# Final layer norm reworked: all eight token tiles resident in the weight ring, statistics batched by halves, gain multiply split between two engines

A Trainium2 kernel in raw Bass, reviewed for correctness before it was run.

## The reference

~~~python
import math
import jax, jax.numpy as jnp
from jax import lax
import numpy as np
D_MODEL = 1024
BATCH = 1
SEQ = 1024
DEPTH = 1
CHUNK = 64
Q_BLOCK = 128
ATTN_WIDTH = D_MODEL // 2
POOL_WIDTH = D_MODEL - ATTN_WIDTH
DIFF_HEAD_DIM = 64
N_ATTN_HEADS = ATTN_WIDTH // (2 * DIFF_HEAD_DIM)
POOL_WINDOWS = (2, 4, 8, 16)
N_POOL_GROUPS = len(POOL_WINDOWS)
POOL_GROUP = POOL_WIDTH // N_POOL_GROUPS
IN_COLS = 3 * ATTN_WIDTH + POOL_WIDTH
N_BUCKETS = 32
MAX_DISTANCE = 128
N_EXPERTS = 32
TOP_K = 4
D_FF = D_MODEL
SWIGLU_LIMIT = 7.0
SWIGLU_ALPHA = 1.702
EXPERT_BLOCK = 128
DEEPNORM_ALPHA = (2.0 * DEPTH) ** 0.25
DEEPNORM_BETA = (8.0 * DEPTH) ** -0.25
LN_EPS = 1e-5
kernel_name = "hybrid_diffattn_pool_moe_deepnorm_adaln"
def layer_norm(x, g=None, b=None, eps=LN_EPS):
    xf = x.astype(jnp.float32)
    mu = jnp.mean(xf, axis=-1, keepdims=True)
    var = jnp.mean(jnp.square(xf - mu), axis=-1, keepdims=True)
    y = (xf - mu) * lax.rsqrt(var + eps)
    if g is not None:
        y = y * g.astype(jnp.float32) + b.astype(jnp.float32)
    return y.astype(x.dtype)
def rms_norm(x, g, eps=LN_EPS):
    xf = x.astype(jnp.float32)
    y = xf * lax.rsqrt(jnp.mean(jnp.square(xf), axis=-1, keepdims=True) + eps)
    return (y * g.astype(jnp.float32)).astype(x.dtype)
def modulate(h, shift, scale):
    return h * (1.0 + scale[:, None, :]) + shift[:, None, :]
def t5_bucket(rel):
    nb = N_BUCKETS // 2
    ret = (rel > 0).astype(jnp.int32) * nb
    n = jnp.abs(rel)
    max_exact = nb // 2
    nf = jnp.maximum(n, 1).astype(jnp.float32)
    large = max_exact + (jnp.log(nf / max_exact) / math.log(MAX_DISTANCE / max_exact)
                         * (nb - max_exact)).astype(jnp.int32)
    large = jnp.minimum(large, nb - 1)
    return ret + jnp.where(n < max_exact, n, large)
def diff_attention(q, k, v, lam, rel_bias):
    S = q.shape[1]
    scale = DIFF_HEAD_DIM ** -0.5
    neg = jnp.finfo(jnp.float32).min
    outs = []
    for i in range(S // Q_BLOCK):
        q0 = i * Q_BLOCK
        kend = q0 + Q_BLOCK
        qb = q[:, q0:kend]
        kb = k[:, :kend]
        vb = v[:, :kend]
        s = jnp.einsum('bqhmd,bkhmd->bhmqk', qb, kb).astype(jnp.float32) * scale
        qpos = q0 + jnp.arange(Q_BLOCK, dtype=jnp.int32)
        kpos = jnp.arange(kend, dtype=jnp.int32)
        bias = rel_bias.astype(jnp.float32)[t5_bucket(kpos[None, :] - qpos[:, None])]
        bias = jnp.transpose(bias, (2, 0, 1))
        mask = (kpos[None, :] // CHUNK) <= (qpos[:, None] // CHUNK)
        s = jnp.where(mask, s + bias[None, :, None], neg)
        p = jax.nn.softmax(s, axis=-1)
        a = p[:, :, 0] - lam * p[:, :, 1]
        outs.append(jnp.einsum('bhqk,bkhe->bqhe', a.astype(vb.dtype), vb))
    return jnp.concatenate(outs, axis=1)
def pool_mixer(u, w_pool, b_pool, pool_scale):
    B, S, C = u.shape
    uf = u.astype(jnp.float32)
    cs = jnp.concatenate([jnp.zeros((B, 1, C), jnp.float32), jnp.cumsum(uf, axis=1)], axis=1)
    t = jnp.arange(S, dtype=jnp.int32)
    groups = []
    for g, w in enumerate(POOL_WINDOWS):
        lo_c, hi_c = g * POOL_GROUP, (g + 1) * POOL_GROUP
        lo = jnp.maximum(t + 1 - w, 0)
        win_sum = cs[:, 1:, lo_c:hi_c] - cs[:, lo, lo_c:hi_c]
        cnt = jnp.minimum(t + 1, w).astype(jnp.float32)[None, :, None]
        groups.append(win_sum / cnt - uf[..., lo_c:hi_c])
    pooled = jnp.stack(groups, axis=2).astype(u.dtype)
    y = jnp.einsum('bsgc,gcd->bsgd', pooled, w_pool) + b_pool
    return y.reshape(B, S, C) * pool_scale
def moe_ffn(h, w_router, b_router, w_gate_up, b_gate_up, w_down, b_down):
    N, D = h.shape
    logits = (h @ w_router + b_router).astype(jnp.float32)
    top_v, top_i = lax.top_k(logits, TOP_K)
    gates = jax.nn.softmax(top_v, axis=-1)
    NK = N * TOP_K
    flat_e = top_i.reshape(-1).astype(jnp.int32)
    flat_tok = jnp.arange(NK, dtype=jnp.int32) // TOP_K
    flat_g = gates.reshape(-1)
    order = jnp.argsort(flat_e)
    sorted_e = flat_e[order]
    sorted_tok = flat_tok[order]
    sorted_g = flat_g[order]
    counts = jnp.bincount(flat_e, length=N_EXPERTS).astype(jnp.int32)
    padded = ((counts + EXPERT_BLOCK - 1) // EXPERT_BLOCK) * EXPERT_BLOCK
    pad_end = jnp.cumsum(padded)
    pad_start = pad_end - padded
    start = jnp.cumsum(counts) - counts
    rank = jnp.arange(NK, dtype=jnp.int32) - start[sorted_e]
    dest = pad_start[sorted_e] + rank
    n_blocks = -(-NK // EXPERT_BLOCK) + N_EXPERTS
    P = n_blocks * EXPERT_BLOCK
    row_tok = jnp.full((P,), N, jnp.int32).at[dest].set(sorted_tok)
    h_pad = jnp.concatenate([h, jnp.zeros((1, D), h.dtype)], axis=0)[row_tok]
    h_pad = h_pad.reshape(n_blocks, EXPERT_BLOCK, D)
    block_e = jnp.searchsorted(pad_end, jnp.arange(n_blocks, dtype=jnp.int32) * EXPERT_BLOCK, side='right')
    block_e = jnp.minimum(block_e, N_EXPERTS - 1).astype(jnp.int32)
    def expert_block(args):
        xb, e = args
        hgu = xb @ w_gate_up[e] + b_gate_up[e]
        gate = jnp.minimum(hgu[:, :D_FF], SWIGLU_LIMIT)
        up = jnp.clip(hgu[:, D_FF:], -SWIGLU_LIMIT, SWIGLU_LIMIT)
        act = (up + 1.0) * (gate * jax.nn.sigmoid(SWIGLU_ALPHA * gate))
        return act @ w_down[e] + b_down[e]
    y_pad = lax.map(expert_block, (h_pad, block_e)).reshape(P, D)
    y_sorted = y_pad[dest] * sorted_g[:, None].astype(y_pad.dtype)
    return jax.ops.segment_sum(y_sorted, sorted_tok, num_segments=N)
def setup_inputs(seed: int = 0) -> dict:
    key = jax.random.key(seed)
    ks = jax.random.split(key, 26)
    f32 = jnp.float32
    nrm = lambda k, shape, s: jax.random.normal(k, shape, f32) * s
    D, L, E, H = D_MODEL, DEPTH, N_EXPERTS, N_ATTN_HEADS
    return {
        "x": nrm(ks[0], (BATCH, SEQ, D), 1.0),
        "c": nrm(ks[1], (BATCH, D), 1.0),
        "w_ada": nrm(ks[2], (L, D, 6 * D), 0.5 * D ** -0.5),
        "b_ada": nrm(ks[3], (L, 6 * D), 0.01),
        "w_in": nrm(ks[4], (L, D, IN_COLS), D ** -0.5),
        "lambda_q1": nrm(ks[5], (L, DIFF_HEAD_DIM), 0.1),
        "lambda_k1": nrm(ks[6], (L, DIFF_HEAD_DIM), 0.1),
        "lambda_q2": nrm(ks[7], (L, DIFF_HEAD_DIM), 0.1),
        "lambda_k2": nrm(ks[8], (L, DIFF_HEAD_DIM), 0.1),
        "subln_g": 1.0 + nrm(ks[9], (L, 2 * DIFF_HEAD_DIM), 0.1),
        "rel_bias": nrm(ks[10], (N_BUCKETS, H), 0.5),
        "w_pool": nrm(ks[11], (L, N_POOL_GROUPS, POOL_GROUP, POOL_GROUP), POOL_GROUP ** -0.5),
        "b_pool": nrm(ks[12], (L, N_POOL_GROUPS, POOL_GROUP), 0.01),
        "pool_scale": 1.0 + nrm(ks[13], (L, POOL_WIDTH), 0.1),
        "w_out": nrm(ks[14], (L, D, D), D ** -0.5 * DEEPNORM_BETA),
        "ln1_g": 1.0 + nrm(ks[15], (L, D), 0.1),
        "ln1_b": nrm(ks[16], (L, D), 0.01),
        "w_router": nrm(ks[17], (L, D, E), D ** -0.5),
        "b_router": nrm(ks[18], (L, E), 0.01),
        "w_gate_up": nrm(ks[19], (L, E, D, 2 * D_FF), D ** -0.5),
        "b_gate_up": nrm(ks[20], (L, E, 2 * D_FF), 0.01),
        "w_down": nrm(ks[21], (L, E, D_FF, D), D_FF ** -0.5 * DEEPNORM_BETA),
        "b_down": nrm(ks[22], (L, E, D), 0.01),
        "ln2_g": 1.0 + nrm(ks[23], (L, D), 0.1),
        "ln2_b": nrm(ks[24], (L, D), 0.01),
    }
def reference(x, c, w_ada, b_ada, w_in, lambda_q1, lambda_k1, lambda_q2, lambda_k2, subln_g,
              rel_bias, w_pool, b_pool, pool_scale, w_out, ln1_g, ln1_b, w_router, b_router,
              w_gate_up, b_gate_up, w_down, b_down, ln2_g, ln2_b):
    B, S, D = x.shape
    A = ATTN_WIDTH
    cond = jax.nn.silu(c)
    for l in range(DEPTH):
        mod = cond @ w_ada[l] + b_ada[l]
        sh1, sc1, g1, sh2, sc2, g2 = jnp.split(mod, 6, axis=-1)
        h = modulate(layer_norm(x), sh1, sc1)
        proj = h @ w_in[l]
        q = proj[..., :A].reshape(B, S, N_ATTN_HEADS, 2, DIFF_HEAD_DIM)
        k = proj[..., A:2 * A].reshape(B, S, N_ATTN_HEADS, 2, DIFF_HEAD_DIM)
        v = proj[..., 2 * A:3 * A].reshape(B, S, N_ATTN_HEADS, 2 * DIFF_HEAD_DIM)
        u = proj[..., 3 * A:]
        lam_init = 0.8 - 0.6 * math.exp(-0.3 * l)
        lam = (jnp.exp(jnp.sum(lambda_q1[l].astype(jnp.float32) * lambda_k1[l].astype(jnp.float32)))
               - jnp.exp(jnp.sum(lambda_q2[l].astype(jnp.float32) * lambda_k2[l].astype(jnp.float32)))
               + lam_init)
        o = diff_attention(q, k, v, lam, rel_bias)
        o = rms_norm(o, subln_g[l]) * (1.0 - lam_init)
        p = pool_mixer(u, w_pool[l], b_pool[l], pool_scale[l])
        mix = jnp.concatenate([o.reshape(B, S, A), p], axis=-1) @ w_out[l]
        x = layer_norm(DEEPNORM_ALPHA * x + g1[:, None, :] * mix, ln1_g[l], ln1_b[l])
        h2 = modulate(layer_norm(x), sh2, sc2)
        y = moe_ffn(h2.reshape(B * S, D), w_router[l], b_router[l], w_gate_up[l], b_gate_up[l],
                    w_down[l], b_down[l]).reshape(B, S, D)
        x = layer_norm(DEEPNORM_ALPHA * x + g2[:, None, :] * y, ln2_g[l], ln2_b[l])
    return x
_drawn_inputs = setup_inputs
def setup_inputs(seed=0):
    import zlib
    import numpy as np
    out = dict(_drawn_inputs(seed))
    spreads = {}
    factors = {'b_ada': 6.403,
     'lambda_q1': 200.0,
     'lambda_k1': 8.0,
     'lambda_q2': 8.0,
     'lambda_k2': 8.0,
     'subln_g': 5.283,
     'rel_bias': 4.17,
     'b_pool': 8.0,
     'pool_scale': 5.219,
     'ln1_b': 4.928,
     'b_router': 25.421,
     'b_gate_up': 54.578,
     'b_down': 39.984,
     'ln2_b': 5.711}
    for name, (base, spread) in spreads.items():
        noise = np.random.default_rng([zlib.crc32(name.encode()), seed]).standard_normal(out[name].shape)
        drawn = base * np.exp(spread * noise) if base else spread * noise
        out[name] = __import__('jax').numpy.asarray(drawn.astype(out[name].dtype))
    for name, factor in factors.items():
        out[name] = (out[name] * factor).astype(out[name].dtype)
    return out
~~~

## The kernel before

This version passed the check below.

Parts that the change does not touch are left out, as marked.

~~~python
from contextlib import ExitStack
import concourse.bass as bass
from concourse import mybir
ALU = mybir.AluOpType
ACT = mybir.ActivationFunctionType
F32 = mybir.dt.float32
BF16 = mybir.dt.bfloat16
I32 = mybir.dt.int32
U32 = mybir.dt.uint32
AX = mybir.AxisListType.X
P = 128
D = 1024
S = 1024
KT = D // P
TT = S // P
HEADS = 4
HD = 64
WINDOWS = (2, 4, 8, 16)
PAD = max(WINDOWS)
E = 32
TOPK = 4
SLOTS = 1024
GROUP = 384
WIDTHS = tuple(range(P, GROUP + 1, 32))
MAX_GROUPS = 42
X_PER_BANK = {1: 4, 2: 2, 3: 1}
STEPS_HEAD = 56
GT = 48
CHUNK = 8 * 512
ALPHA = 2.0 ** 0.25
EPS = 1e-5
LIMIT = 7.0
SIG = 1.702
LAM_INIT = 0.2
MASKED = -1.0e30
NEAR = 2 * P
REL = 3 * P
def build(nc, x, cols_in, rows_in, lnrows, rel_bias, bucket_hot, w_ada, w_head, w_u, w_pool,
          w_out, w_router, w_gu, w_dn, b_moe, out):
    bias_dram = nc.dram_tensor("bias_dram", [HEADS, REL], F32, kind="Internal").ap()
    h2_dram = nc.dram_tensor("h2_dram", [2 * S, D], F32, kind="Internal").ap()
    acc_dram = nc.dram_tensor("acc_dram", [2 * S, D], F32, kind="Internal").ap()
    slot_dram = nc.dram_tensor("slot_dram", [E * SLOTS + P, 2], I32, kind="Internal").ap()
    with ExitStack() as ctx:
        def sb(name, shape, dt=F32):
            return ctx.enter_context(nc.sbuf_tensor(name, shape, dt))
        def sem(name):
            return ctx.enter_context(nc.semaphore(name))
        ring = sb("ring", [P, 6, CHUNK])
        xarea = sb("xarea", [P, TT * D])
        harea = sb("harea", [P, KT * S])
        rows = sb("rows", [P, 5, D])
        near = sb("near", [P, HEADS, NEAR])
        ubuf = sb("ubuf", [P, 3, PAD + S])
        cols = sb("cols", [P, 41])
        vecs = sb("vecs", [P, E + 4 * HD])
        ident = sb("ident", [P, P])
        tri = sb("tri", [P, P], BF16)
        ones = sb("ones", [P, P], BF16)
        wpool = sb("wpool", [P, 4, P])
        wrout = sb("wrout", [P, KT, E])
        relb = sb("relb", [E, HEADS])
        silu = sb("silu", [P, 2, KT])
        cedge = sb("cedge", [P, PAD])
        lamv = sb("lamv", [P, 2, HD])
        iog = sb("iog", [1, GT])
        mod = sb("mod", [P, 24])
        st = sb("st", [P, 4, 6])
        mv = sb("mv", [P, 2])
        ln = sb("ln", [P, 4])
        lam = sb("lam", [P, 6])
        sm = sb("sm", [P, 2, 4])
        ss = sb("ss", [P, 3, TT * HEADS])
        cnt16 = sb("cnt16", [P, 2, PAD])
        top = sb("top", [P, TT, 8])
        topi = sb("topi", [P, TT, 8], U32)
        topf = sb("topf", [P, TT, TOPK])
        gsum = sb("gsum", [P, 3, TT])
        gate = sb("gate", [P, TT, TOPK])
        iote = sb("iote", [P, 2, E])
        maskb = sb("maskb", [P, TT, E], BF16)
        dest = sb("dest", [P, TT * TOPK])
        desti = sb("desti", [P, TT * TOPK], I32)
        entry = sb("entry", [P, TT, TOPK, 2], I32)
        tokid = sb("tokid", [P, TT], I32)
        gtab = sb("gtab", [1, 7 * GT], I32)
        code_in = sb("code_in", [P, 3, 2], I32)
        code_mid = sb("code_mid", [P, 3, 2], I32)
        code_out = sb("code_out", [P, 3, 2], I32)
        bex = sb("bex", [P, 24])
        bdg = sb("bdg", [P, 8])
        ps = ctx.enter_context(nc.psum_tensor("ps", [P, 8, 512], F32))
        def bank(b, n=1):
            return ps[:, b:b + n, :].rearrange("p b n -> p (b n)")
        X = xarea[:].rearrange("p (t d) -> p t d", t=TT)
        hT = harea[:].rearrange("p (k s) -> p k s", k=KT)
        whead = ring[:, 1, 0:KT * 384].rearrange("p (k n) -> p k n", k=KT)
        wu = ring[:, 0, :].rearrange("p (k n) -> p k n", k=KT)
        adac = [ring[:, i, :].rearrange("p (k n) -> p k n", k=KT) for i in range(4)]
        att = ring[:, 2:4, :].rearrange("p a n -> p (a n)")
        qT = att[:, 0:1024]
        kT = att[:, 1024:2048]
        vv = att[:, 2048:3072]
        pr = att[:, 3072:7168].rearrange("p (a m s) -> p a m s", a=2, m=2)
        aT = att[:, 7168:8192]
        mixT = ring[:, 4:6, :].rearrange("p a n -> p (a n)").rearrange("p (k s) -> p k s", k=KT)
        xh = mixT
        hot = ubuf[0:E, 0, 0:REL]
# ... lines 109 to 111 left out
        silu_wide = ubuf[:].rearrange("p i n -> p (i n)")[:, 0:KT * P].rearrange("p (k m) -> p k m", k=KT)
        wout = [ring[:, i, :].rearrange("p (k n) -> p k n", k=KT) for i in range(2)]
        oall = rows[:, 0:4, :].rearrange("p a n -> p (a n)").rearrange("p (q h e) -> p q h e", q=TT, h=HEADS)
        tmp = ring[:, 2:4, :].rearrange("p a n -> p (a n)").rearrange("p (i d) -> p i d", i=8)
        r1, x1, ax, xn, h2 = (tmp[:, i, :] for i in range(5))
        h2T = tmp[:, 5, :].rearrange("p (k s) -> p k s", k=KT)
        hotk = rows[:, 0, :].rearrange("p (j e) -> p j e", e=E)
        logits = rows[:, 2, 0:TT * E].rearrange("p (t e) -> p t e", e=E)
        mask = rows[:, 2, TT * E:2 * TT * E].rearrange("p (t e) -> p t e", e=E)
        hotr = rows[:, 1, :].rearrange("p (j e) -> p j e", e=E)
        slotpat = near[:].rearrange("p h n -> p (h n)").bitcast(I32)
        xg = xarea[:, 0:3 * D].rearrange("p (b d) -> p b d", b=3)
        ysb = xarea[:, 3 * D:6 * D].rearrange("p (b d) -> p b d", b=3)
        xT = harea[:, 0:KT * GROUP].rearrange("p (k n) -> p k n", k=KT)
        actT = harea[:, KT * GROUP:2 * KT * GROUP].rearrange("p (k n) -> p k n", k=KT)
        yT = harea[:, 6144:6144 + 2 * GROUP].rearrange("p (i n) -> p i n", i=2)
        et = xarea[:, 6 * D:6 * D + 4 * GROUP].rearrange("p (i n) -> p i n", i=4)
        eg = et[:, 0:2, :]
        eu = et[:, 2:4, :]
        es = ubuf[:].rearrange("p i n -> p (i n)")[:, 0:4 * GROUP].rearrange("p (i n) -> p i n", i=4)
        esig = es[:, 0:2, :]
        eprod = es[:, 2:4, :]
        wslot = [ring[:, i, :].rearrange("p (k n) -> p k n", k=KT) for i in range(6)]
        zeros = xarea[:, 6 * D:8 * D]
        cols_loaded = sem("cols_loaded")
        small_loaded = sem("small_loaded")
        x_loaded = [sem(f"x_loaded{i}") for i in range(2)]
        ada_loaded = [sem(f"ada_loaded{i}") for i in range(4)]
        wu_loaded = sem("wu_loaded")
        head_loaded = sem("head_loaded")
        wout_loaded = sem("wout_loaded")
        rows_loaded = sem("rows_loaded")
        consts = sem("consts")
        pool_step = sem("pool_step")
        dve_step = sem("dve_step")
        act_step = sem("act_step")
        sig_ready = sem("sig_ready")
        silu_ready = sem("silu_ready")
        brow_psum = sem("brow_psum")
        brow_ready = sem("brow_ready")
        brow_stored = sem("brow_stored")
        near_loaded = sem("near_loaded")
        flip_psum = sem("flip_psum")
        near_ready = sem("near_ready")
        ada_psum = sem("ada_psum")
        mod_ready = sem("mod_ready")
        var_ready = sem("var_ready")
        root_ready = sem("root_ready")
        norm_ready = sem("norm_ready")
        xh_ready = sem("xh_ready")
        h_psum = sem("h_psum")
# ... lines 163 to 219 left out
        esig_ready = sem("esig_ready")
        act_ready = sem("act_ready")
        dn_psum = sem("dn_psum")
        yT_ready = sem("yT_ready")
        bdg_ready = sem("bdg_ready")
        xt_psum = sem("xt_psum")
        xt_ready = sem("xt_ready")
        yt_psum = sem("yt_psum")
        y_ready = sem("y_ready")
        codes_loaded = sem("codes_loaded")
        codes_held = sem("codes_held")
        codes_moved = sem("codes_moved")
        gathered = sem("gathered")
        scattered = sem("scattered")
        x_here = sem("x_here")
        y_added = sem("y_added")
        pool_waited = sem("pool_waited")
        experts_done = sem("experts_done")
        sp_waited = sem("sp_waited")
        pe_left = sem("pe_left")
        acc_loaded = [sem(f"acc_loaded{i}") for i in range(2)]
        fn_ready = sem("fn_ready")
        fg_ready = sem("fg_ready")
        out_ready = sem("out_ready")
        out_stored = [sem(f"out_stored{i}") for i in range(2)]
        block = ctx.enter_context(nc.Block())
        @block.sync
        def _(sp):
            sp.dma_start(cols[:], cols_in).then_inc(cols_loaded, 16)
            for hf in range(2):
                sp.dma_start(X[:, 4 * hf:4 * hf + 4, :],
                             x[hf * 512:hf * 512 + 512, :].rearrange("(t p) d -> p t d", p=P)).then_inc(x_loaded[hf], 16)
            for i in range(4):
                sp.dma_start(ring[:, i, :], w_ada[i]).then_inc(ada_loaded[i], 16)
            sp.dma_start(relb[:], rel_bias).then_inc(small_loaded, 16)
            sp.dma_start(hot, bucket_hot).then_inc(small_loaded, 16)
            sp.dma_start(vecs[:], rows_in.partition_broadcast(P)).then_inc(small_loaded, 16)
            sp.dma_start(wpool[:], w_pool).then_inc(small_loaded, 16)
            sp.dma_start(wrout[:], w_router).then_inc(small_loaded, 16)
            sp.wait_ge(brow_ready, 1)
            sp.dma_start(bias_dram, brow).then_inc(brow_stored, 16)
            sp.wait_ge(ada_psum, 1)
            sp.dma_start(ring[:, 0, :], w_u).then_inc(wu_loaded, 16)
            sp.wait_ge(ada_psum, 2)
            sp.dma_start(ring[:, 1, 0:KT * 384], w_head[0]).then_inc(head_loaded, 16)
            sp.wait_ge(brow_stored, 16)
            band = bass.AP(bias_dram.tensor, 0, [[1, P], [REL, HEADS], [1, NEAR]])
            sp.dma_start(nearup.rearrange("p (h n) -> p h n", h=HEADS), band).then_inc(near_loaded, 16)
            with sp.Fori(1, HEADS) as h:
                sp.wait_ge(qkv_psum, 3 * h)
                sp.dma_start(ring[:, 1, 0:KT * 384],
                             w_head[bass.ds(h, 1)].rearrange("a p n -> (a p) n")).then_inc(head_loaded, 16)
            sp.wait_ge(u_psum, 4)
            sp.dma_start(ring[:, 0, :], w_out[0]).then_inc(wout_loaded, 16)
            sp.wait_ge(qkv_psum, 3 * HEADS)
            sp.dma_start(ring[:, 1, :], w_out[1]).then_inc(wout_loaded, 16)
            sp.wait_ge(on_ready, 1)
            for i in range(2):
                sp.dma_start(ring[:, 2 + i % 2, :], w_ada[4 + i]).then_inc(ada_loaded[2 + i % 2], 16)
            sp.wait_ge(oT_psum, TT)
            sp.dma_start(rows[:], lnrows[0:5].partition_broadcast(P)).then_inc(rows_loaded, 16)
            for i in range(2, 8):
                sp.wait_ge(row_psum, i - 1)
                sp.dma_start(ring[:, 2 + i % 2, :], w_ada[4 + i]).then_inc(ada_loaded[2 + i % 2], 16)
            sp.wait_ge(zero_ready, 1)
            sp.dma_start(slot_dram[0:E * SLOTS, :].rearrange("(p a) c -> p (a c)", p=P), slotpat[:, 0:512]).then_inc(slots_cleared, 16)
            for t in range(TT):
                sp.wait_ge(ax_ready, t + 1)
                sp.dma_start(acc_dram[t * P:(t + 1) * P, :], ax).then_inc(ax_stored, 16)
                sp.wait_ge(h2_ready, t + 1)
                sp.dma_start(h2_dram[t * P:(t + 1) * P, :], h2).then_inc(h2_stored, 16)
            sp.wait_ge(zero_ready, 2)
            for dram in (h2_dram, acc_dram):
                for i in range(4):
                    sp.dma_start(dram[S + i * 256:S + (i + 1) * 256, :].rearrange("(p a) d -> p (a d)", p=P),
                                 zeros).then_inc(pads_stored, 16)
            sp.wait_ge(groups_ready, 1)
            with sp.Fori(0, MAX_GROUPS) as g:
                w = sp.value_load(gtab[0:1, bass.ds(g, 1)], min_val=0, max_val=GROUP)
                e = sp.value_load(gtab[0:1, bass.ds(g + 3 * GT, 1)], min_val=0, max_val=E - 1)
                with sp.If(w > 0):
                    for c in range(6):
                        if c == 1:
                            sp.wait_ge(x_here, g + 1)
                            sp.sem_inc(sp_waited, 1)
                        if c < 4:
                            sp.wait_ge(gu_psum, 8 * g + 2 * c + 2)
                        else:
                            sp.wait_ge(dn_psum, 8 * g + 4 * (c - 4) + 4)
                        sp.dma_start(ring[:, c, :],
                                     (w_gu[bass.ds(e, 1), c] if c < 4 else w_dn[bass.ds(e, 1), c - 4])
                                     .rearrange("a p n -> (a p) n")).then_inc(w_loaded[c], 16)
            sp.dma_start(rows[:, 3:5, :], lnrows[5:7].partition_broadcast(P)).then_inc(rows_loaded, 16)
            sp.wait_ge(experts_done, 1)
            def load_acc(t):
                sp.dma_start(tmp[:, t % 2, :], acc_dram[t * P:(t + 1) * P, :]).then_inc(acc_loaded[t % 2], 16)
            load_acc(0)
            load_acc(1)
            for t in range(TT):
                if t + 2 < TT:
                    sp.wait_ge(fn_ready, t + 1)
                    load_acc(t + 2)
                sp.wait_ge(out_ready, t + 1)
                sp.dma_start(out[0, t * P:(t + 1) * P, :], tmp[:, 6 + t % 2, :]).then_inc(out_stored[t % 2], 16)
            for i in range(2):
                sp.wait_ge(out_stored[i], 16 * TT // 2)
        @block.gpsimd
        def _(pool):
            step = [0]
            def link(ins):
                step[0] += 1
                ins.then_inc(pool_step, 1)
                pool.wait_ge(pool_step, step[0])
            link(pool.memset(ident[:], 0.0))
            pool.affine_select(out=ident[:], in_=ident[:], compare_op=ALU.not_equal, fill=1.0, base=0,
                               pattern=[[-1, P]], channel_multiplier=1).then_inc(consts, 1)
            pool.memset(ones[:], 1.0).then_inc(consts, 1)
            link(pool.memset(code_in[:], 0))
            link(pool.memset(flip, 0.0))
            pool.affine_select(out=flip, in_=flip, compare_op=ALU.not_equal, fill=1.0, base=1 - P,
                               pattern=[[1, P]], channel_multiplier=1).then_inc(consts, 1)
            link(pool.memset(tri[:], 1.0))
            pool.affine_select(out=tri[:], in_=tri[:], compare_op=ALU.is_gt, fill=0.0, base=0,
                               pattern=[[1, P]], channel_multiplier=-1).then_inc(consts, 1)
            pool.iota(iote[:, 0, :], [[1, E]], base=0, channel_multiplier=0, allow_small_or_imprecise_dtypes=True).then_inc(consts, 1)
# ... lines 345 to 351 left out
            for t in range(TT):
                for which, gain in ((0, rows[:, 3, :]), (1, rows[:, 2, :])):
                    n = 2 * t + which
                    if n == 0:
# ... lines 356 to 361 left out
            for j in range(TT * TOPK):
                pool.indirect_dma_start(out=slot_dram, out_offset=bass.IndirectOffsetOnAxis(ap=desti[:, j:j + 1], axis=0),
                                        in_=entry[:, j // TOPK, j % TOPK, :], in_offset=None,
                                        bounds_check=E * SLOTS - 1, oob_is_err=True).then_inc(slots_written, 16)
            pool.wait_ge(slots_written, 16 * TT * TOPK)
# ... lines 367 to 395 left out
            with pool.Fori(0, MAX_GROUPS) as g:
                w = pool.value_load(gtab[0:1, bass.ds(g, 1)], min_val=0, max_val=GROUP)
                with pool.If(w > 0):
# ... lines 399 to 406 left out
                    pool.tensor_copy(code_mid[:], code_in[:]).then_inc(codes_moved, 1)
                    pool.wait_ge(codes_moved, g + 1)
                    absorb()
                    with pool.If(nx == 1):
                        pool.sem_inc(x_here, 1)
                    for blocks in (1, 2, 3):
                        with pool.If(nx == blocks + 1):
                            gather(g + 2, blocks, row, total_next)
                    for blocks in (1, 2, 3):
                        with pool.If(nb == blocks):
                            pool.wait_ge(y_ready, 8 * g + 24)
                            absorb()
                            for b in range(blocks):
                                pool.indirect_dma_start(out=acc_dram, out_offset=bass.IndirectOffsetOnAxis(ap=code_out[:, b, 0:1], axis=0),
                                                        in_=ysb[:, b, :], in_offset=None, bounds_check=2 * S - 1,
                                                        oob_is_err=True, compute_op=ALU.add).then_inc(scattered, 16)
                            pool.wait_ge(scattered, 16 * total)
                            pool.sem_inc(y_added, 1)
                    pool.sem_inc(pool_waited, 1)
            pool.sem_inc(experts_done, 1)
            pool.wait_ge(rows_loaded, 32)
            for t in range(TT):
                pool.wait_ge(fn_ready, t + 1)
                if t >= 2:
                    pool.wait_ge(out_ready, t - 1)
                pool.tensor_tensor(tmp[:, 4 + t % 2, :], tmp[:, 2 + t % 2, :], rows[:, 3, :], ALU.mult).then_inc(fg_ready, 1)
        @block.tensor
        def _(pe):
            mm = nc.tensor.matmul
            tr = nc.tensor.transpose
            pe.wait_ge(small_loaded, 80)
            mm(ps[0:HEADS, 7, 0:REL], relb[:], hot, start=True, stop=True).then_inc(brow_psum, 1)
            pe.wait_ge(silu_ready, 1)
            def ada_cols(c, w, col):
                for ct in range(4):
                    for k in range(KT):
                        last = mm(ps[:, 6, col + ct:col + ct + 1], w[:, k, ct * P:(ct + 1) * P], silu[:, 0, k:k + 1],
                                  start=(k == 0), stop=(k == KT - 1))
                return last
            for i in range(4):
                pe.wait_ge(ada_loaded[i], 16)
                ada_cols(i, adac[i], 4 * i).then_inc(ada_psum, 1)
            pe.wait_ge(near_loaded, 16)
            pe.wait_ge(consts, 3)
            for i in range(2):
                last = mm(ps[:, i, :], flip, nearup[:, i * 512:(i + 1) * 512], start=True, stop=True)
            last.then_inc(flip_psum, 1)
            for hf in range(2):
                pe.wait_ge(xh_ready, 4 * hf + 4)
                for k in range(KT):
                    n = 8 * hf + k
                    if n >= 2:
                        pe.wait_ge(h_ready, n - 1)
                    for b in range(4):
                        last = tr(ps[:, 4 + n % 2, b * P:(b + 1) * P], xh[:, 4 * hf + b, k * P:(k + 1) * P], ident[:])
                    last.then_inc(h_psum, 1)
            pe.wait_ge(h_ready, 16)
            pe.wait_ge(wu_loaded, 16)
            pe.wait_ge(near_ready, 1)
            def pool_map(g):
                pe.wait_ge(pooled_ready, g + 1)
                if g:
                    pe.wait_ge(pool_out, g)
                for hf in range(2):
                    last = mm(ps[:, 4 + hf, :], wpool[:, g, :], ubuf[:, 2, PAD + hf * 512:PAD + hf * 512 + 512], start=True, stop=True)
                last.then_inc(pool_psum, 1)
            for g in range(4):
# ... lines 474 to 658 left out
        def _(act):
            A = nc.scalar.activation
# ... lines 661 to 663 left out
            A(lam[:, 2:4], lam[:, 0:2], ACT.Exp).then_inc(lam_ready, 1)
            def root(n):
                act.wait_ge(var_ready, n + 1)
                A(ln[:, 1:2], ln[:, 0:1], ACT.Sqrt).then_inc(root_ready, 1)
            for t in range(TT):
                root(t)
                act.wait_ge(norm_ready, t + 1)
                A(xh[:, t, :], X[:, t, :], ACT.Identity, bias=ln[:, 3:4], scale=ln[:, 2:3]).then_inc(xh_ready, 1)
            act.wait_ge(mod_ready, 1)
            for n in range(16):
                act.wait_ge(h_psum, n + 1)
                A(hT[:, n % 8, (n // 8) * 512:(n // 8) * 512 + 512], ps[:, 4 + n % 2, :], ACT.Identity,
                  bias=mod[:, n % 8:n % 8 + 1], scale=mod[:, 8 + n % 8:9 + n % 8]).then_inc(h_ready, 1)
            act.sem_inc(p_ready, 16)
            act.sem_inc(at_ready, TT)
            with act.Fori(0, HEADS) as h:
                for j in range(2):
                    act.wait_ge(qkv_psum, 3 * h + j + 1)
                    A((qT, kT)[j], bank(2 * j, 2), ACT.Copy, scale=(HD ** -0.5, 1.0)[j]).then_inc(qk_ready, 1)
                act.wait_ge(qkv_psum, 3 * h + 3)
                A(vv, bank(4, 2), ACT.Copy).then_inc(v_ready, 1)
# ... lines 685 to 700 left out
            act.wait_ge(ss_ready, 1)
            A(ss[:, 1, :], ss[:, 0, :], ACT.Sqrt).then_inc(root_ready, 1)
            for t in range(TT):
                root(TT + 2 * t)
                act.wait_ge(norm_ready, TT + 2 * t + 1)
                if t:
                    act.wait_ge(h2_ready, t)
                A(xn, r1, ACT.Identity, bias=ln[:, 3:4], scale=ln[:, 2:3]).then_inc(xn_ready, 1)
                act.wait_ge(x1_ready, t + 1)
                if t:
                    act.wait_ge(ax_stored, 16 * t)
                A(ax, x1, ACT.Copy, scale=ALPHA).then_inc(ax_ready, 1)
                root(TT + 2 * t + 1)
                act.wait_ge(norm_ready, TT + 2 * t + 2)
                A(xn, x1, ACT.Identity, bias=ln[:, 3:4], scale=ln[:, 2:3]).then_inc(xn_ready, 1)
                for b in range(2):
                    act.wait_ge(h2T_psum, 2 * t + b + 1)
# ... lines 718 to 722 left out
            def sigmoids(g, w):
                for j in range(KT):
                    act.wait_ge(g_ready, 8 * g + j + 1)
                    act.wait_ge(act_ready, 8 * g + 8 + j - 1)
                    A(esig[:, j % 2, 0:w], eg[:, j % 2, 0:w], ACT.Sigmoid, scale=SIG).then_inc(esig_ready, 1)
            def move_down(g, w):
                act.wait_ge(bdg_ready, g + 1)
                for d in range(KT):
                    act.wait_ge(dn_psum, 8 * g + 8 + d + 1)
                    act.wait_ge(yt_psum, 8 * g + 8 + d - 1)
                    A(yT[:, d % 2, 0:w], ps[:, 4 + d % 2, 0:w], ACT.Identity, bias=bdg[:, d:d + 1],
                      scale=mod[:, 16 + d:17 + d]).then_inc(yT_ready, 1)
            def load_biases(e):
                act.dma_start(bex[:], b_moe[bass.ds(e, 1)].rearrange("a p n -> (a p) n")).then_inc(bex_loaded, 16)
            act.wait_ge(groups_ready, 1)
            act.wait_ge(yT_cleared, 1)
            load_biases(act.value_load(gtab[0:1, 3 * GT:3 * GT + 1], min_val=0, max_val=E - 1))
            act.sem_inc(act_ready, 8)
            act.sem_inc(yT_ready, 8)
            act.sem_inc(yt_psum, 8)
            with act.Fori(0, MAX_GROUPS) as g:
                nb = act.value_load(gtab[0:1, bass.ds(g + 5 * GT, 1)], min_val=0, max_val=3)
                for blocks in (1, 2, 3):
                    with act.If(nb == blocks):
                        sigmoids(g, blocks * P)
                        act.wait_ge(act_ready, 8 * g + 16)
                        en = act.value_load(gtab[0:1, bass.ds(g + 1 + 3 * GT, 1)], min_val=0, max_val=E - 1)
                        load_biases(en)
                        move_down(g, blocks * P)
                        act.wait_ge(bex_loaded, 16 * g + 32)
                        act.sem_inc(act_step, 1)
            for t in range(TT):
                root(3 * TT + t)
                act.wait_ge(norm_ready, 3 * TT + t + 1)
                if t >= 2:
                    act.wait_ge(fg_ready, t - 1)
                A(tmp[:, 2 + t % 2, :], tmp[:, t % 2, :], ACT.Identity, bias=ln[:, 3:4], scale=ln[:, 2:3]).then_inc(fn_ready, 1)
        @block.vector
        def _(dve):
            V = nc.vector
            step = [0]
            def link(ins):
                step[0] += 1
                ins.then_inc(dve_step, 1)
                dve.wait_ge(dve_step, step[0])
            roots = [0]
            def stats(src, n, first_free=None):
                for i in range(2):
                    ins = V.bn_stats(st[:, i, :], src[:, i * 512:(i + 1) * 512])
                    if i:
                        link(ins)
                    else:
                        ins.then_inc(dve_step, 1)
                        step[0] += 1
                link(V.bn_aggr(mv[:], st[:, 0:2, :].rearrange("p a b -> p (a b)")))
                if first_free:
                    dve.wait_ge(*first_free)
                V.tensor_scalar(ln[:, 0:1], mv[:, 1:2], EPS, None, ALU.add).then_inc(var_ready, 1)
                dve.wait_ge(root_ready, roots[0] + 1)
                roots[0] += 1
                link(V.reciprocal(ln[:, 2:3], ln[:, 1:2]))
                V.scalar_tensor_tensor(out=ln[:, 3:4], in0=mv[:, 0:1], scalar=-1.0, in1=ln[:, 2:3],
                                       op0=ALU.mult, op1=ALU.mult).then_inc(norm_ready, 1)
                dve.wait_ge(norm_ready, n + 1)
            dve.wait_ge(sig_ready, 1)
            V.tensor_tensor(silu[:, 0, :], silu[:, 1, :], cols[:, 0:KT], ALU.mult).then_inc(silu_ready, 1)
# ... lines 789 to 793 left out
            link(V.tensor_copy(brow, ps[0:HEADS, 7, 0:REL]))
            V.tensor_scalar(brow, brow, brow[:, 0:1], None, ALU.subtract).then_inc(brow_ready, 1)
            dve.wait_ge(lam_ready, 1)
            link(V.tensor_tensor(lam[:, 4:5], lam[:, 3:4], lam[:, 2:3], ALU.subtract))
            link(V.tensor_scalar(lam[:, 5:6], lam[:, 4:5], -LAM_INIT, None, ALU.add))
            for t in range(TT):
                if t % 4 == 0:
                    dve.wait_ge(x_loaded[t // 4], 16)
                stats(X[:, t, :], t, (xh_ready, t) if t else None)
            dve.wait_ge(ada_psum, 4)
            link(V.tensor_tensor(mod[:, 0:16], ps[:, 6, 0:16], cols[:, 8:24], ALU.add))
            V.tensor_scalar(mod[:, 8:16], mod[:, 8:16], 1.0, None, ALU.add).then_inc(mod_ready, 1)
            dve.wait_ge(flip_psum, 1)
            V.tensor_copy(near[:].rearrange("p h n -> p (h n)"), bank(0, 2)).then_inc(near_ready, 1)
# ... lines 808 to 812 left out
            for g, w in enumerate(WINDOWS):
                dve.wait_ge(u_psum, g + 1)
                ins = V.tensor_copy(ubuf[:, 0, PAD:], bank(2 * (g % 2), 2))
                ins.then_inc(u_ready, 1)
                dve.wait_ge(u_ready, g + 1)
                if g:
# ... lines 819 to 836 left out
            with dve.Fori(0, HEADS) as h:
                inner = [0]
                def hlink(ins):
                    inner[0] += 1
                    ins.then_inc(dve_step, 1)
                    dve.wait_ge(dve_step, loop_base + inner[0] + STEPS_HEAD * h)
                def softmax_max(q):
                    kend = (q + 1) * P
                    nk = min(NEAR, kend)
                    for m in range(2):
# ... lines 847 to 850 left out
                        hlink(V.tensor_reduce(sm[:, m, 0:1], s[:, 0:kend], AX, ALU.max))
                        V.tensor_scalar(sm[:, m, 1:2], sm[:, m, 0:1], -1.0, None, ALU.mult).then_inc(max_ready, 1)
                def combine(q):
                    kend = (q + 1) * P
# ... lines 855 to 876 left out
            link(V.tensor_reduce(ss[:, 2, :], osq, AX, ALU.add))
            V.tensor_scalar(ss[:, 0, :], ss[:, 2, :], 1.0 / P, EPS, ALU.mult, ALU.add).then_inc(ss_ready, 1)
            dve.wait_ge(root_ready, roots[0] + 1)
            roots[0] += 1
# ... lines 881 to 899 left out
            for t in range(TT):
                dve.wait_ge(mix_psum, t + 1)
                V.tensor_tensor(r1, bank(2 * (t % 2), 2), rows[:, 0, :], ALU.mult).then_inc(mix_read, 1)
                dve.wait_ge(mix_read, t + 1)
                link(V.scalar_tensor_tensor(out=r1, in0=X[:, t, :], scalar=ALPHA, in1=r1, op0=ALU.mult, op1=ALU.add))
                stats(r1, TT + 2 * t, (xn_ready, 2 * t) if t else None)
                dve.wait_ge(xg_ready, 2 * t + 1)
                V.tensor_tensor(x1, xn, rows[:, 4, :], ALU.add).then_inc(x1_ready, 1)
                dve.wait_ge(x1_ready, t + 1)
                stats(x1, TT + 2 * t + 1, (xn_ready, 2 * t + 1))
                dve.wait_ge(xg_ready, 2 * t + 2)
                if t:
                    dve.wait_ge(h2T_psum, 2 * t)
                    dve.wait_ge(h2_stored, 16 * t)
                V.tensor_tensor(h2, xn, rows[:, 1, :], ALU.add).then_inc(h2_ready, 1)
            V.memset(zeros, 0.0).then_inc(zero_ready, 1)
            dve.wait_ge(log_psum, TT)
# ... lines 917 to 991 left out
            def activate(g, w):
# ... lines 993 to 998 left out
                for j in range(KT):
# ... lines 1000 to 1006 left out
                    if j == 0:
                        dve.wait_ge(dn_psum, 8 * g + 8)
                    else:
                        finish(j - 1)
                    dve.wait_ge(eu_step, 8 * g + j + 1)
# ... lines 1012 to 1027 left out
                                    ps[:, 6 + d % 2, 0:blocks * P].rearrange("p (b n) -> p b n", n=P),
                                    code_out[:, 0:blocks, 1:2].bitcast(F32).to_broadcast([P, blocks, P]), ALU.mult).then_inc(y_ready, 1)
            dve.sem_inc(gu_read, 2)
            dve.sem_inc(y_ready, 16)
            nb0 = dve.value_load(gtab[0:1, 5 * GT:5 * GT + 1], min_val=0, max_val=3)
            for blocks in (1, 2, 3):
                with dve.If(nb0 == blocks):
                    move_x(0, blocks)
            with dve.Fori(0, MAX_GROUPS) as g:
                nb = dve.value_load(gtab[0:1, bass.ds(g + 5 * GT, 1)], min_val=0, max_val=3)
                nx = dve.value_load(gtab[0:1, bass.ds(g + GT, 1)], min_val=0, max_val=3)
                for blocks in (1, 2, 3):
                    with dve.If(nb == blocks):
                        activate(g, blocks * P)
                for blocks in (1, 2, 3):
                    with dve.If(nx == blocks):
                        move_x(g + 1, blocks)
                for blocks in (1, 2, 3):
                    with dve.If(nb == blocks):
                        results(g, blocks)
            dve.wait_ge(rows_loaded, 32)
            for t in range(TT):
                dve.wait_ge(acc_loaded[t % 2], 16 * (t // 2 + 1))
                stats(tmp[:, t % 2, :], 3 * TT + t, (fn_ready, t) if t else None)
                dve.wait_ge(fg_ready, t + 1)
                if t >= 2:
                    dve.wait_ge(out_stored[t % 2], 16 * (t // 2))
                V.tensor_tensor(tmp[:, 6 + t % 2, :], tmp[:, 4 + t % 2, :], rows[:, 4, :], ALU.add).then_inc(out_ready, 1)
def buckets():
    import math
    import numpy as np
    rel = np.arange(REL) - (NEAR - 1)
    n = np.abs(rel)
    large = 8 + (np.log(np.maximum(n, 1).astype(np.float32) / np.float32(8)) / np.float32(math.log(16.0))
                 * np.float32(8)).astype(np.int32)
    bucket = (rel > 0) * 16 + np.where(n < 8, n, np.minimum(large, 15))
    hot = np.zeros((32, REL), np.float32)
    hot[bucket, np.arange(REL)] = 1.0
    return hot
def kernel(**inputs):
    import numpy as np
    import concourse.bacc as bacc
    from concourse.bass_utils import run_bass_kernel_spmd
    a = {k: np.asarray(v) for k, v in inputs.items()}
    def columns(v):
        return v.reshape(-1, P).T
    def tiles(w, n):
        k, m = w.shape
        return w.reshape(k // P, P, m // n, n).transpose(2, 1, 0, 3).reshape(m // n, P, k // P * n)
# ... lines 1077 to 1079 left out
    cols = np.concatenate([columns(a["c"][0]), columns(b_ada[0]), columns(b_ada[1]), columns(b_ada[5]),
                           a["subln_g"][0][:, None], a["b_pool"][0].T, columns(a["pool_scale"][0])], axis=1)
    rows_in = np.concatenate([a["b_router"][0], a["lambda_q1"][0], a["lambda_k1"][0], a["lambda_q2"][0], a["lambda_k2"][0]])
    lnrows = np.stack([b_ada[2], b_ada[3], b_ada[4], a["ln1_g"][0], a["ln1_b"][0], a["ln2_g"][0], a["ln2_b"][0]])
# ... lines 1084 to 1103 left out
    args = [nc.dram_tensor(k, v.shape, mybir.dt.from_np(v.dtype), kind="ExternalInput").ap() for k, v in arrays.items()]
    out = nc.dram_tensor("out_0_dram", (1, S, D), F32, kind="ExternalOutput").ap()
# ... lines 1106 to 1109 left out
~~~

## The change

The last layer norm no longer cycles through a few double-buffered tiles. After the experts finish, four DMAs bring the whole accumulator into ring slots 0 and 1 as `fin`. Mean and variance are computed for four tiles at a time, so one square root and one reciprocal serve a half. Scale, gain and bias are then applied in place, the gain on GpSimd for the tiles in `FIN_POOL` and on VectorE for the others, and each finished tile is stored straight from `fin`.

~~~diff
--- before.py
+++ after.py
@@ -28,8 +28,9 @@
 GT = 48
 CHUNK = 8 * 512
 ALPHA = 2.0 ** 0.25
 EPS = 1e-5
+FIN_POOL = (1, 3, 5, 7)
 LIMIT = 7.0
 SIG = 1.702
 LAM_INIT = 0.2
 MASKED = -1.0e30
@@ -67,8 +68,11 @@
         mod = sb("mod", [P, 24])
         st = sb("st", [P, 4, 6])
         mv = sb("mv", [P, 2])
         ln = sb("ln", [P, 4])
+        fst = sb("fst", [P, TT, 2, 6])
+        fmv = sb("fmv", [P, TT, 2])
+        fln = sb("fln", [P, 4, TT])
         lam = sb("lam", [P, 6])
         sm = sb("sm", [P, 2, 4])
         ss = sb("ss", [P, 3, TT * HEADS])
         cnt16 = sb("cnt16", [P, 2, PAD])
@@ -132,8 +136,9 @@
         esig = es[:, 0:2, :]
         eprod = es[:, 2:4, :]
         wslot = [ring[:, i, :].rearrange("p (k n) -> p k n", k=KT) for i in range(6)]
         zeros = xarea[:, 6 * D:8 * D]
+        fin = ring[:, 0:2, :].rearrange("p a n -> p (a n)").rearrange("p (t d) -> p t d", t=TT)
         cols_loaded = sem("cols_loaded")
         small_loaded = sem("small_loaded")
         x_loaded = [sem(f"x_loaded{i}") for i in range(2)]
         ada_loaded = [sem(f"ada_loaded{i}") for i in range(4)]
@@ -237,8 +242,11 @@
         experts_done = sem("experts_done")
         sp_waited = sem("sp_waited")
         pe_left = sem("pe_left")
         acc_loaded = [sem(f"acc_loaded{i}") for i in range(2)]
+        fvar_ready = sem("fvar_ready")
+        froot_ready = sem("froot_ready")
+        fnorm_ready = sem("fnorm_ready")
         fn_ready = sem("fn_ready")
         fg_ready = sem("fg_ready")
         out_ready = sem("out_ready")
         out_stored = [sem(f"out_stored{i}") for i in range(2)]
@@ -310,18 +318,14 @@
                                      (w_gu[bass.ds(e, 1), c] if c < 4 else w_dn[bass.ds(e, 1), c - 4])
                                      .rearrange("a p n -> (a p) n")).then_inc(w_loaded[c], 16)
             sp.dma_start(rows[:, 3:5, :], lnrows[5:7].partition_broadcast(P)).then_inc(rows_loaded, 16)
             sp.wait_ge(experts_done, 1)
-            def load_acc(t):
-                sp.dma_start(tmp[:, t % 2, :], acc_dram[t * P:(t + 1) * P, :]).then_inc(acc_loaded[t % 2], 16)
-            load_acc(0)
-            load_acc(1)
+            for i in range(TT // 2):
+                sp.dma_start(fin[:, 2 * i:2 * i + 2, :],
+                             acc_dram[2 * i * P:(2 * i + 2) * P, :].rearrange("(t p) d -> p t d", p=P)).then_inc(acc_loaded[i % 2], 16)
             for t in range(TT):
-                if t + 2 < TT:
-                    sp.wait_ge(fn_ready, t + 1)
-                    load_acc(t + 2)
                 sp.wait_ge(out_ready, t + 1)
-                sp.dma_start(out[0, t * P:(t + 1) * P, :], tmp[:, 6 + t % 2, :]).then_inc(out_stored[t % 2], 16)
+                sp.dma_start(out[0, t * P:(t + 1) * P, :], fin[:, t, :]).then_inc(out_stored[t % 2], 16)
             for i in range(2):
                 sp.wait_ge(out_stored[i], 16 * TT // 2)
         @block.gpsimd
         def _(pool):
@@ -424,13 +428,11 @@
                             pool.sem_inc(y_added, 1)
                     pool.sem_inc(pool_waited, 1)
             pool.sem_inc(experts_done, 1)
             pool.wait_ge(rows_loaded, 32)
-            for t in range(TT):
+            for t in FIN_POOL:
                 pool.wait_ge(fn_ready, t + 1)
-                if t >= 2:
-                    pool.wait_ge(out_ready, t - 1)
-                pool.tensor_tensor(tmp[:, 4 + t % 2, :], tmp[:, 2 + t % 2, :], rows[:, 3, :], ALU.mult).then_inc(fg_ready, 1)
+                pool.tensor_tensor(fin[:, t, :], fin[:, t, :], rows[:, 3, :], ALU.mult).then_inc(fg_ready, 1)
         @block.tensor
         def _(pe):
             mm = nc.tensor.matmul
             tr = nc.tensor.transpose
@@ -750,14 +752,14 @@
                         load_biases(en)
                         move_down(g, blocks * P)
                         act.wait_ge(bex_loaded, 16 * g + 32)
                         act.sem_inc(act_step, 1)
-            for t in range(TT):
-                root(3 * TT + t)
-                act.wait_ge(norm_ready, 3 * TT + t + 1)
-                if t >= 2:
-                    act.wait_ge(fg_ready, t - 1)
-                A(tmp[:, 2 + t % 2, :], tmp[:, t % 2, :], ACT.Identity, bias=ln[:, 3:4], scale=ln[:, 2:3]).then_inc(fn_ready, 1)
+            for hf in range(2):
+                act.wait_ge(fvar_ready, hf + 1)
+                A(fln[:, 1, 4 * hf:4 * hf + 4], fln[:, 0, 4 * hf:4 * hf + 4], ACT.Sqrt).then_inc(froot_ready, 1)
+                act.wait_ge(fnorm_ready, hf + 1)
+                for t in range(4 * hf, 4 * hf + 4):
+                    A(fin[:, t, :], fin[:, t, :], ACT.Identity, bias=fln[:, 3, t:t + 1], scale=fln[:, 2, t:t + 1]).then_inc(fn_ready, 1)
         @block.vector
         def _(dve):
             V = nc.vector
             step = [0]
@@ -1045,15 +1047,37 @@
                 for blocks in (1, 2, 3):
                     with dve.If(nb == blocks):
                         results(g, blocks)
             dve.wait_ge(rows_loaded, 32)
+            for hf in range(2):
+                for t in range(4 * hf, 4 * hf + 4):
+                    if t % 2 == 0:
+                        dve.wait_ge(acc_loaded[(t // 2) % 2], 16 * (t // 4 + 1))
+                    for i in range(2):
+                        ins = V.bn_stats(fst[:, t, i, :], fin[:, t, i * 512:(i + 1) * 512])
+                        if t % 4 < 3 or i == 0:
+                            step[0] += 1
+                            ins.then_inc(dve_step, 1)
+                link(ins)
+                for t in range(4 * hf, 4 * hf + 4):
+                    ins = V.bn_aggr(fmv[:, t, :], fst[:, t, :, :].rearrange("p a b -> p (a b)"))
+                    if t % 4 < 3:
+                        step[0] += 1
+                        ins.then_inc(dve_step, 1)
+                link(ins)
+                part = slice(4 * hf, 4 * hf + 4)
+                V.tensor_scalar(fln[:, 0, part], fmv[:, part, 1], EPS, None, ALU.add).then_inc(fvar_ready, 1)
+                dve.wait_ge(froot_ready, hf + 1)
+                link(V.reciprocal(fln[:, 2, part], fln[:, 1, part]))
+                V.scalar_tensor_tensor(out=fln[:, 3, part], in0=fmv[:, part, 0], scalar=-1.0, in1=fln[:, 2, part],
+                                       op0=ALU.mult, op1=ALU.mult).then_inc(fnorm_ready, 1)
             for t in range(TT):
-                dve.wait_ge(acc_loaded[t % 2], 16 * (t // 2 + 1))
-                stats(tmp[:, t % 2, :], 3 * TT + t, (fn_ready, t) if t else None)
-                dve.wait_ge(fg_ready, t + 1)
-                if t >= 2:
-                    dve.wait_ge(out_stored[t % 2], 16 * (t // 2))
-                V.tensor_tensor(tmp[:, 6 + t % 2, :], tmp[:, 4 + t % 2, :], rows[:, 4, :], ALU.add).then_inc(out_ready, 1)
+                if t in FIN_POOL:
+                    dve.wait_ge(fg_ready, FIN_POOL.index(t) + 1)
+                else:
+                    dve.wait_ge(fn_ready, t + 1)
+                    link(V.tensor_tensor(fin[:, t, :], fin[:, t, :], rows[:, 3, :], ALU.mult))
+                V.tensor_tensor(fin[:, t, :], fin[:, t, :], rows[:, 4, :], ALU.add).then_inc(out_ready, 1)
 def buckets():
     import math
     import numpy as np
     rel = np.arange(REL) - (NEAR - 1)
~~~

## The check

The check is the build for the chip, then a run in the instruction-level simulator with its race detector on. The run must end, and the outputs must be finite and agree with the reference within bounds. The ways it can end:

A. it passes
B. a data race: two accesses to the same memory (SBUF, PSUM or DRAM) that nothing orders, a PSUM bank conflict among them
C. a semaphore race: a wait that different increments can meet, or an increment or clear that is not ordered with a wait and can change what the wait sees
D. deadlock or hang: instructions wait on each other for ever, whether the build finds the cycle, the simulator stops, or the run times out
E. NaN or inf turns up in an output or on the way
F. wrong values: finite, but they differ from the reference by more than the check allows
G. a read of memory that was never written or still holds another tile's data, or an access out of bounds
H. the build refuses the kernel: no space, an operand or instruction that the hardware rules do not allow, or a check of the builder such as low-precision accumulation
I. the chip stops the program with an error

## The review, before the run

**Load semaphores (least trusted place).** SP issues four loads back to back after `sp.wait_ge(experts_done, 1)`. Each ends in `.then_inc(acc_loaded[i % 2], 16)`, so loads 0 and 2 share `acc_loaded[0]` and loads 1 and 3 share `acc_loaded[1]`. Nothing in the loop waits between them.

VectorE waits `acc_loaded[(t // 2) % 2], 16 * (t // 4 + 1)`:
- t=0: `acc_loaded[0]` ≥ 16
- t=2: `acc_loaded[1]` ≥ 16
- t=4: `acc_loaded[0]` ≥ 32
- t=6: `acc_loaded[1]` ≥ 32

The waits for 32 need both loads, so they are sound. The waits for 16 are not. With loads 0 and 2 both in flight, 16 can come from load 0, from load 2 or from a mixture. The Trainium skill's DMA page warns of exactly this: engines finish independently, a later transfer's increments can fill an earlier one's count, and issue from one queue does not order completion.

The earlier code was safe with the same two semaphores. `load_acc(t + 2)` followed `sp.wait_ge(fn_ready, t + 1)`, which ordered the second increment after the consumer's wait. The change removed that wait. The final loads have no such chain, unlike the separate semaphores of `x_loaded` and the first four `ada_loaded` loads. The bytes at stake are `fin[:, 0:4, :]`, read by `bn_stats`. The only way out is if the detector counts same-queue DMAs as completing in order.

**Reuse of ring slots 0 and 1.** The last readers are PE's gate-up matmuls of the last active group. PE then issues the down projection and the transposes in order. GpSimd waits `y_ready` at `8 * g + 24`, then `scattered`, then raises `experts_done`. SP waits on that, so old reads and weight loads precede the new writes. Slots 2 and 3 relied on the same chain before.

**DRAM.** `acc_dram` is read after `scattered` is complete. Safe.

**Step counts on VectorE.** Each half has eight `bn_stats`. Seven increment in the loop and the eighth through `link(ins)`. The four `bn_aggr` work the same way. Each instruction increments once and the wait equals the running total.

**Statistics handshake.** `fvar_ready`, `froot_ready` and `fnorm_ready` each reach 2, with one producer and waits of `hf + 1`. The reciprocal is linked before `scalar_tensor_tensor` reads row 2. ScalarE reads rows 2 and 3 after `fnorm_ready`. The second half writes other columns of `fln`.

**In-place tiles.** ScalarE overwrites `fin[:, t, :]` after its half's statistics. Odd tiles go from `fn_ready` to GpSimd to `fg_ready` at index + 1. Even tiles wait `fn_ready`, and the multiply is linked before the add. `out_ready` gates the store. No buffer is refilled.

**Stores.** `out_stored[t % 2]` is waited on only at its full total, 16·4 = 64. Several stores in flight are harmless there.

**Deadlock.** ScalarE needs only VectorE statistics. VectorE finishes both halves before waiting on `fn_ready` or `fg_ready`. GpSimd waits only on ScalarE and `rows_loaded`. There is no cycle.

**Space and shapes.** `fin` is 2·4096 = 8·1024 floats. The new tensors cost 384 + 64 + 128 = 576 bytes per partition. The listed allocations come to about 212.2 kB against the about 212,800 bytes usable, which is tight but fits. The load of 256 rows as `(t p) d -> p t d` matches `[P, 2, D]`. `bn_stats` sees 512 elements.

**Numerics.** Epsilon is added before the root and the bias is −mean·rstd, the same formula as `stats`. Nothing is read unwritten if the loads have landed.

A: 0.19
B: 0.06
C: 0.69
D: 0.01
E: 0.01
F: 0.01
G: 0.01
H: 0.02
I: 0.00

Forecast: C

## The result

The version failed with a semaphore race.

~~~text
SemaphoreRace: DVE (I-8600) waits for semaphore $213 acc_loaded0 >= 16, which can be met by SP (I-243) (incremented it to 16) and also by SP (I-245) (incremented it to 32): on hardware the wait may pass after either.
~~~

## The repair

A later version passed the same check. Against the failing version:

~~~diff
--- before.py
+++ after.py
@@ -236,19 +236,19 @@
         codes_moved = sem("codes_moved")
         gathered = sem("gathered")
         scattered = sem("scattered")
         x_here = sem("x_here")
         y_added = sem("y_added")
         pool_waited = sem("pool_waited")
         experts_done = sem("experts_done")
         sp_waited = sem("sp_waited")
         pe_left = sem("pe_left")
-        acc_loaded = [sem(f"acc_loaded{i}") for i in range(2)]
+        acc_loaded = [sem(f"acc_loaded{i}") for i in range(TT // 2)]
         fvar_ready = sem("fvar_ready")
         froot_ready = sem("froot_ready")
         fnorm_ready = sem("fnorm_ready")
         fn_ready = sem("fn_ready")
         fg_ready = sem("fg_ready")
         out_ready = sem("out_ready")
         out_stored = [sem(f"out_stored{i}") for i in range(2)]
         block = ctx.enter_context(nc.Block())
         @block.sync
@@ -315,19 +315,19 @@
                         else:
                             sp.wait_ge(dn_psum, 8 * g + 4 * (c - 4) + 4)
                         sp.dma_start(ring[:, c, :],
                                      (w_gu[bass.ds(e, 1), c] if c < 4 else w_dn[bass.ds(e, 1), c - 4])
                                      .rearrange("a p n -> (a p) n")).then_inc(w_loaded[c], 16)
             sp.dma_start(rows[:, 3:5, :], lnrows[5:7].partition_broadcast(P)).then_inc(rows_loaded, 16)
             sp.wait_ge(experts_done, 1)
             for i in range(TT // 2):
                 sp.dma_start(fin[:, 2 * i:2 * i + 2, :],
-                             acc_dram[2 * i * P:(2 * i + 2) * P, :].rearrange("(t p) d -> p t d", p=P)).then_inc(acc_loaded[i % 2], 16)
+                             acc_dram[2 * i * P:(2 * i + 2) * P, :].rearrange("(t p) d -> p t d", p=P)).then_inc(acc_loaded[i], 16)
             for t in range(TT):
                 sp.wait_ge(out_ready, t + 1)
                 sp.dma_start(out[0, t * P:(t + 1) * P, :], fin[:, t, :]).then_inc(out_stored[t % 2], 16)
             for i in range(2):
                 sp.wait_ge(out_stored[i], 16 * TT // 2)
         @block.gpsimd
         def _(pool):
             step = [0]
             def link(ins):
@@ -1045,19 +1045,19 @@
                     with dve.If(nx == blocks):
                         move_x(g + 1, blocks)
                 for blocks in (1, 2, 3):
                     with dve.If(nb == blocks):
                         results(g, blocks)
             dve.wait_ge(rows_loaded, 32)
             for hf in range(2):
                 for t in range(4 * hf, 4 * hf + 4):
                     if t % 2 == 0:
-                        dve.wait_ge(acc_loaded[(t // 2) % 2], 16 * (t // 4 + 1))
+                        dve.wait_ge(acc_loaded[t // 2], 16)
                     for i in range(2):
                         ins = V.bn_stats(fst[:, t, i, :], fin[:, t, i * 512:(i + 1) * 512])
                         if t % 4 < 3 or i == 0:
                             step[0] += 1
                             ins.then_inc(dve_step, 1)
                 link(ins)
                 for t in range(4 * hf, 4 * hf + 4):
                     ins = V.bn_aggr(fmv[:, t, :], fst[:, t, :, :].rearrange("p a b -> p (a b)"))
                     if t % 4 < 3:
~~~

## Which parts matter

Each of these was run through the same check:

- only the part of the repair at lines 245 to 245 (from `acc_loaded = [sem(f"acc_loaded{i}") for i in range(2)]`) of the failing version: failed with a semaphore race, as before
- only the part of the repair at lines 324 to 324 (from `acc_dram[2 * i * P:(2 * i + 2) * P, :].rearrange("(t p) d -> p t d", p`) of the failing version: was refused by the build ("IndexError: list index out of range /   line 1130, in kernel: build(nc, *args, out) /   line 254, in build: @block.sync")
- only the part of the repair at lines 1054 to 1054 (from `dve.wait_ge(acc_loaded[(t // 2) % 2], 16 * (t // 4 + 1))`) of the failing version: was refused by the build ("IndexError: list index out of range /   line 1130, in kernel: build(nc, *args, out) /   line 762, in build: @block.vector")
- the repair without its part at lines 245 to 245 (from `acc_loaded = [sem(f"acc_loaded{i}") for i in range(2)]`) of the failing version: was refused by the build ("IndexError: list index out of range /   line 1130, in kernel: build(nc, *args, out) /   line 254, in build: @block.sync")
- the repair without its part at lines 324 to 324 (from `acc_dram[2 * i * P:(2 * i + 2) * P, :].rearrange("(t p) d -> p t d", p`) of the failing version: failed with a semaphore race, as before
- the repair without its part at lines 1054 to 1054 (from `dve.wait_ge(acc_loaded[(t // 2) % 2], 16 * (t // 4 + 1))`) of the failing version: deadlocked ("DeadlockException: Deadlock detected! / simulate(): machine quiescent with 24 timeline(s) still parked — deadlock: /   core 0 I-248: parked on SemWait { wait: SyncWait { sync_type: semaphore, id: 222, ant_name: Some("out_ready"), wait_mode: sem_ge_imm, wait_value: Some(1), wait_reg: None }, receive_overhead_ns: 0 }")

## Why

**The fault.** SP issues four loads of the accumulator with no wait between them, and each ends in `.then_inc(acc_loaded[i % 2], 16)`. With two semaphores, loads i=0 and i=2 both raise `acc_loaded[0]`, and loads i=1 and i=3 both raise `acc_loaded[1]`.

VectorE waits with `dve.wait_ge(acc_loaded[(t // 2) % 2], 16 * (t // 4 + 1))`. At t=0 this is `acc_loaded[0]` at 16, at t=2 `acc_loaded[1]` at 16, and at t=4 and t=6 the same two at 32.

Only t=0 waits for 16 on `acc_loaded[0]`, so that wait is I-8600. The only two increments of that semaphore are load 0, to 16, and load 2, to 32. By those values they are I-243 and I-245. Nothing orders load 2's increment after the wait, so the wait does not show that the data of load 0 is in `fin[:, 0:2, :]`.

The version before used the same two semaphores and passed. There `load_acc(t + 2)` came after `sp.wait_ge(fn_ready, t + 1)`. ScalarE raised `fn_ready` for tile t only after VectorE had waited for tile t's load and computed its statistics. The next increment of the same semaphore was therefore ordered after the earlier wait. Giving all eight tiles their own place in `fin` removed the need to wait for a free buffer. It also removed the wait that kept the semaphore's increments apart.

**The repair.** It makes three edits that work as one:
- the list gets `TT // 2` semaphores, which is four;
- load i raises `acc_loaded[i]`;
- VectorE waits `acc_loaded[t // 2]` at 16.

Each semaphore then has one DMA and one wait, and only that DMA can meet it. This cures the fault, because 16 now means that this particular load is complete.

**What the partial runs show.**
- The longer list alone changes nothing: `i % 2` still selects the first two entries, and the race remains.
- Either index change without the longer list fails in the build with `IndexError`, since the list has two entries.
- With the longer list and the new wait but the old increment, the race remains, because loads 0 and 2 still share `acc_loaded[0]`. By the code, the waits on `acc_loaded[2]` and `acc_loaded[3]` could never be met either, but that run reports the race.
- With the longer list and the new increment but the old wait, the run deadlocks. In code order, SP has issued all four loads and stands at `sp.wait_ge(out_ready, t + 1)` with t=0, as the parked wait for value 1 shows. VectorE raises `out_ready` only in its last loop, after the statistics of both halves. In the second half, at t=4, it waits for `acc_loaded[0]` to reach 32, and that semaphore now gets only 16. So SP waits for VectorE, and VectorE waits for an increment that no instruction makes. The quoted message shows only SP's side; VectorE's is read from the code.

All three edits are therefore needed together. The batched statistics, the `FIN_POOL` split, the in-place tiles and the shared `out_stored` semaphores are untouched by the repair and passed with it.

**Not settled.** The message names only `acc_loaded0`. The wait at t=2 on `acc_loaded[1]` has the same form, with loads 1 and 3, but no run shows it reported alone. Keeping two semaphores and waiting for 32 on both before the first `bn_stats` should also be sound, at the cost of overlap (not run).

## On a chip

It could do harm: the Trainium skill's DMA page says that when two DMAs in flight share a semaphore, the later one's early engine completions can fill the earlier one's count, and it reports stale partitions seen that way on trn2. Here `bn_stats` could then read parts of `fin` that have not landed and give wrong statistics without an error. No run shown tried this kernel on a chip.

## The review in hindsight

The review was right, and its letter matched. The deciding step was to list the value of each wait, "t=0: `acc_loaded[0]` ≥ 16", against the four loads issued back to back, and to see that 16 "can come from load 0, from load 2 or from a mixture". The tool names the same wait and the same two increments.

Comparing with the code before was equally useful. It explained why the same two semaphores had passed: "The change removed that wait." The list of wait values also separated the waits for 32, which need both loads, from the waits for 16.

It left one doubt open, whether the detector "counts same-queue DMAs as completing in order". The run answers that: both increments come from SP, and the checker still treats either as able to meet the wait.

The parts it cleared (space, step counts, in-place order, `out_stored`) stand, since the repaired version passed with them unchanged.

## What to carry to other kernels

When a change gives every tile its own buffer and drops the wait for a free buffer, check what else that wait ordered. It may have been the only thing keeping two DMAs on one semaphore from being in flight together. For each DMA semaphore, list its increments against each wait value: a wait for less than the total is suspect unless every later increment is ordered after that wait, or its transfer cannot be in flight together with those that the wait counts. Otherwise give each transfer in flight its own semaphore, and change the list, the increment and the wait together.
